# A change to a kernel

A Trainium2 kernel in Tile. Each change is traced through the code before it is run; then its result is given, and at the end why.

## The inputs

From the reference program:

~~~python
D_MODEL = 1024
BATCH = 1
SEQ = 1024
DEPTH = 2
GRID_W = 64
CTX_LEN = 256
HEAD = 64
D_RWKV = D_MODEL // 2
H_RWKV = D_RWKV // HEAD
D_CONV = D_MODEL // 4
D_FOUR = D_MODEL - D_RWKV - D_CONV
FOUR_GROUP = 64
G_FOUR = D_FOUR // FOUR_GROUP
LORA_W = 64
LORA_A = 64
LORA_G = 128
D_RWKV_IN = 3 * D_RWKV + 2 * LORA_W + 2 * LORA_A + LORA_G
RWKV_SPLITS = (D_RWKV, 2 * D_RWKV, 3 * D_RWKV, 3 * D_RWKV + LORA_W, 3 * D_RWKV + 2 * LORA_W,
               3 * D_RWKV + 2 * LORA_W + LORA_A, 3 * D_RWKV + 2 * LORA_W + 2 * LORA_A)
D_IN = D_RWKV_IN + 3 * D_CONV + D_FOUR
CONV_W = 3
N_GROUPS = 4
EXPERTS_PER_GROUP = 8
N_EXPERTS = N_GROUPS * EXPERTS_PER_GROUP
TOP_K = 2
D_EXPERT = D_MODEL // 2
MOE_BLOCK = 128
RMS_EPS = 1e-6
GN_EPS = 64e-5
kernel_name = "hybrid_rwkv7_shortconv_fourier_hmoe_dit"
_drawn_inputs = setup_inputs
def setup_inputs(seed: int = 0) -> dict:
    key = jax.random.key(seed)
    k = jax.random.split(key, 32)
    f32 = jnp.float32
    L, D = DEPTH, D_MODEL
    def nrm(i, shape, s):
        return jax.random.normal(k[i], shape, f32) * s
    return {
        "x": nrm(0, (BATCH, SEQ, D), 1.0),
        "c": nrm(1, (BATCH, D), 1.0),
        "ctx": nrm(2, (BATCH, CTX_LEN, D), 1.0),
        "c_ctx": nrm(3, (D,), 1.0),
        "ada_w": nrm(4, (L, D, 6 * D), 0.5 * D ** -0.5),
        "ada_b": nrm(5, (L, 6 * D), 0.02),
        "norm1_g": 1.0 + nrm(6, (L, D), 0.05),
        "norm2_g": 1.0 + nrm(7, (L, D), 0.05),
        "w_in": nrm(8, (L, D, D_IN), D ** -0.5),
        "mu_shift": jax.random.uniform(k[9], (L, D_RWKV_IN), f32),
        "decay_w0": jax.random.uniform(k[10], (L, 2, D_RWKV), f32, -6.0, -1.0),
        "decay_w2": nrm(11, (L, 2, LORA_W, D_RWKV), 0.5 * LORA_W ** -0.5),
        "iclr_a0": nrm(12, (L, 2, D_RWKV), 0.1),
        "iclr_a2": nrm(13, (L, 2, LORA_A, D_RWKV), 0.5 * LORA_A ** -0.5),
        "gate_g2": nrm(14, (L, LORA_G, D_RWKV), LORA_G ** -0.5),
        "k_k": 0.85 + nrm(15, (L, D_RWKV), 0.05),
        "k_a": 1.0 + nrm(16, (L, D_RWKV), 0.05),
        "r_k": nrm(17, (L, H_RWKV, HEAD), 0.1),
        "gn_w": 1.0 + nrm(18, (L, D_RWKV), 0.05),
        "gn_b": nrm(19, (L, D_RWKV), 0.02),
        "conv_w": nrm(20, (L, CONV_W, D_CONV), 0.5),
        "conv_gain": 1.0 + nrm(21, (L, D_CONV), 0.05),
        "four_gain": 1.0 + nrm(22, (L, D_FOUR), 0.05),
        "w_out": nrm(23, (L, D, D), D ** -0.5),
        "router_g_w": nrm(24, (L, D, N_GROUPS), D ** -0.5),
        "router_g_b": nrm(25, (L, N_GROUPS), 0.01),
        "router_e_w": nrm(26, (L, D, N_EXPERTS), D ** -0.5),
        "router_e_b": nrm(27, (L, N_EXPERTS), 0.01),
        "exp_gate": nrm(28, (L, N_EXPERTS, D, D_EXPERT), D ** -0.5),
        "exp_up": nrm(29, (L, N_EXPERTS, D, D_EXPERT), D ** -0.5),
        "exp_down": nrm(30, (L, N_EXPERTS, D_EXPERT, D), D_EXPERT ** -0.5),
        "final_g": 1.0 + nrm(31, (D,), 0.05),
    }
def setup_inputs(seed=0):
    import zlib
    import numpy as np
    out = dict(_drawn_inputs(seed))
    spreads = {}
    factors = {'decay_w2': 4.782,
     'iclr_a0': 5.141,
     'k_a': 2.698,
     'gn_w': 4.719,
     'gn_b': 7.865,
     'conv_gain': 3.537,
     'four_gain': 3.595,
     'router_g_b': 20.278,
     'router_e_b': 21.201,
     'norm2_g': 2.686}
    for name, (base, spread) in spreads.items():
        noise = np.random.default_rng([zlib.crc32(name.encode()), seed]).standard_normal(out[name].shape)
        drawn = base * np.exp(spread * noise) if base else spread * noise
        out[name] = __import__('jax').numpy.asarray(drawn.astype(out[name].dtype))
    for name, factor in factors.items():
        out[name] = (out[name] * factor).astype(out[name].dtype)
    return out
~~~

## The kernel

This version passes the check below. Parts that the changes do not touch are left out, as marked.

~~~python
import math
import numpy as np
from contextlib import contextmanager, nullcontext
import concourse.bass as bass
import concourse.tile as tile
import concourse.bacc as bacc
from concourse import mybir
F32 = mybir.dt.float32
F32R = mybir.dt.float32r
I32 = mybir.dt.int32
U32 = mybir.dt.uint32
AF = mybir.ActivationFunctionType
OP = mybir.AluOpType
AX = mybir.AxisListType
PSUM = bass.MemoryType.PSUM
DRAM = bass.MemoryType.DRAM
P = 128
D = 1024
L = 1024
LC = 256
T = L + LC
NT = T // P
# ... lines 23 to 28 left out
C = 64
NCH = T // C
# ... lines 31 to 42 left out
HT, HC = T // 2, NCH // 2
# ... lines 44 to 47 left out
for _n, _w in (("g1", 8), ("mu", 15), ("w0", 8), ("a0", 8), ("kk", 4), ("ka", 4), ("rk", 4), ("gnw", 4),
# ... lines 49 to 52 left out
class Pace:
    def __init__(self, tc):
        self.tc, self.points, self.left, self.later, self.last = tc, [], 0.0, [], None
        self.open = False
    HOLD = 1e9
    def go(self):
        if self.cost == self.HOLD:
            self.left = 0.0
# ... lines 61 to 64 left out
    def point(self, mm, weight):
        self.points.append((mm.ins, weight))
# ... lines 67 to 80 left out
    def feed(self, n):
        points, self.points = self.points, []
        total = sum(w for _, w in points)
        for ins, w in points:
            self.left += w * n / total
            first = True
            while self.cost is not None and self.left > self.cost / 2:
                self.left -= self.cost
# ... lines 89 to 94 left out
class K:
    def __init__(self, tc, a):
        self.tc, self.nc, self.a = tc, tc.nc, a
    def vec(self, n, i=0, w=None):
        o, ww = VOFF[n]
        return self.vt[:, o + i:o + i + (w or 1)]
# ... lines 101 to 105 left out
        return self.sp.tile(shape, dt, name="hl", bufs=NH)
# ... lines 107 to 122 left out
        before = {}
# ... lines 124 to 130 left out
    def split(self, hi, lo, src, eng=None):
        nc = self.nc
        nc.scalar.activation(hi, src, AF.Copy)
        (eng or nc.vector).tensor_tensor(lo, src, hi.bitcast(F32), op=OP.subtract)
    def consts(self, pool):
        nc, a = self.nc, self.a
        self.ident = pool.tile([P, P], F32, name="ident")
        nc.sync.dma_start(self.ident, a["ident"])
# ... lines 139 to 166 left out
    def ada(self, cols, wt, bt, ps, dst=None):
        nc, a = self.nc, self.a
        st = {}
        part = [slice(32 * q, 32 * q + 2) for q in range(2 * len(cols))]
        half = [(l, slice(c0 + q * 512, c0 + (q + 1) * 512)) for l, c0 in cols for q in range(2)]
        def loads(k):
            ws = []
            for l, c0 in cols:
                ws.append(wt())
                nc.sync.dma_start(ws[-1], a["ada_w"][l, k * P:(k + 1) * P, c0:c0 + 1024])
            if k == KD - 1:
                st["b"] = bt()
                for p, (l, cs) in zip(part, half):
                    nc.sync.dma_start(st["b"][p, :], a["ada_b"][l, cs][None, :].to_broadcast([2, 512]))
            return ws
        def work(k, ws):
            if k == 0:
                st["ps"] = ps()
            for q, p in enumerate(part):
                nc.tensor.matmul(st["ps"][p, :], self.cc[:, k, :], ws[q // 2][:, q % 2 * 512:q % 2 * 512 + 512],
                                 start=(k == 0), stop=(k == KD - 1))
# ... lines 188 to 190 left out
            for q, (p, (l, cs)) in enumerate(zip(part, half)):
                nc.vector.tensor_tensor(b[p, :], st["ps"][p, :], b[p, :], op=OP.add)
                if dst is None:
# ... lines 194 to 196 left out
                for j in range(4):
                    nc.tensor.matmul(pt[:, 2 * j:2 * j + 2], b[p, j * P:(j + 1) * P], self.ident[p, p], start=True,
                                     stop=True)
                nc.vector.tensor_copy(dst[:, 4 * q:4 * q + 4].rearrange("p q s -> p (q s)"), pt[:, :8])
        return [(lambda k=k: loads(k), lambda ws, k=k: work(k, ws)) for k in range(KD)]
    def norm_tile(self, xt, sp, n=D):
# ... lines 203 to 207 left out
        nc.scalar.activation(sd, ss, AF.Sqrt, bias=self.eps[:, 0:1], scale=1.0 / n)
        r = sp.tile([P, 1], F32, name="nrm_r")
        nc.vector.reciprocal(r, sd)
        return r
    def begin(self, l):
        tc, nc = self.tc, self.nc
        self.hp = tc.alloc_tile_pool(name="hp", bufs=1, reuse_waits="tile")
        self.hh = self.hp.tile([P, KD, T], F32R, name="hh")
        self.hl_ = self.hp.tile([P, KD, T], F32R, name="hl")
        self.n1 = tc.alloc_tile_pool(name="n1", bufs=2, reuse_waits="tile")
        self.n1p = tc.alloc_tile_pool(name="n1p", bufs=2, space=PSUM, reuse_waits="tile")
        self.am = self.n1.tile([P, 8, 2], F32, name="am", bufs=1)
        self.vt = self.vts[l]
        self.pre = {}
    def begun(self):
        self.n1p.release()
        self.n1.release()
    def weights(self, l, j):
        hp = self.hp
        wr = hp.tile([P, KD, P], F32, name="wr")
        self.nc.sync.dma_start(wr, self.a["w_in"][l, j])
        wh = hp.tile([P, KD, P], F32R, name="wh", bufs=2)
        wl = hp.tile([P, KD, P], F32R, name="wl", bufs=2)
        self.split(wh, wl, wr)
        return wh, wl
    def scales(self):
        nc = self.nc
        nc.vector.scalar_tensor_tensor(self.am, self.mc[:, 8:16], 1.0,
                                       self.vec("g1", 0, 8)[:, :, None].to_broadcast([P, 8, 2]),
                                       op0=OP.add, op1=OP.mult)
    def norm1(self, t0, xs):
        nc = self.nc
        n, w = len(xs), 1 if t0 < 2 else 0
        for k in range(KD):
            ps = self.n1p.tile([P, 512], F32, name="n1ps", bufs=4)
            for i, xn in enumerate(xs):
                nc.tensor.transpose(ps[:, i * P:(i + 1) * P], xn[:, k * P:(k + 1) * P], self.ident)
            hf = self.n1.tile([P, 512], F32, name="hf", bufs=3)
            if k % 2:
                nc.scalar.activation(hf[:, :n * P], ps[:, :n * P], AF.Identity, bias=self.mc[:, k, w:w + 1],
                                     scale=self.am[:, k, w:w + 1])
            else:
                nc.vector.tensor_scalar(hf[:, :n * P], ps[:, :n * P], self.am[:, k, w:w + 1],
                                        self.mc[:, k, w:w + 1], op0=OP.mult, op1=OP.add)
            sl = slice(t0 * P, (t0 + n) * P)
            self.split(self.hh[:, k, sl], self.hl_[:, k, sl], hf[:, :n * P], nc.gpsimd if k % 4 == 3 else None)
    def start(self, x):
        nc, tc = self.nc, self.tc
        self.begin(0)
        wp = tc.alloc_tile_pool(name="ad", bufs=2, side="right", reuse_waits="tile")
        pp = tc.alloc_tile_pool(name="adp", bufs=1, space=PSUM, reuse_waits="tile")
        w_a = lambda: wp.tile([P, 1024], F32, name="w", bufs=10)
        p_a = lambda: pp.tile([P, 512], F32, name="ps", bufs=2)
        b_a = lambda: wp.tile([P, 512], F32, name="b", bufs=2)
        mc = self.ada([(0, 0), (0, D)], w_a, b_a, p_a, self.mc)
        xs = []
        for t in range(NT):
            xt = wp.tile([P, D], F32, name="xt", bufs=NT)
            nc.sync.dma_start(xt, x[t * P:(t + 1) * P, :])
            r = self.norm_tile(xt, wp)
            nc.vector.tensor_scalar(xt, xt, r, None, op0=OP.mult)
            xs.append(xt)
            if t == 1:
                for loads, work in mc:
                    work(loads())
                self.scales()
        for j in (12, 13):
            self.pre[j] = self.weights(0, j)
        for t0, n in ((0, 2), (2, 4), (6, 4)):
            self.norm1(t0, xs[t0:t0 + n])
        for p in (pp, wp):
            p.release()
        self.begun()
    def inproj(self, l, last):
        nc, tc, a = self.nc, self.tc, self.a
        t0_, ns = (2, 1) if last else (0, 2)
        tl = slice(t0_ * P, T)
        hh, hl = self.hh, self.hl_
        sp = tc.alloc_tile_pool(name="ip", bufs=1, reuse_waits="tile")
        un = tc.alloc_tile_pool(name="un", bufs=1, side="right", reuse_waits="tile")
        pp = tc.alloc_tile_pool(name="ipp", bufs=1, space=PSUM, reuse_waits="tile")
        qp = tc.alloc_tile_pool(name="ipq", bufs=1, space=PSUM, reuse_waits="tile")
        up = tc.alloc_tile_pool(name="unp", bufs=1, space=PSUM, side="right", reuse_waits="tile")
# ... lines 291 to 298 stand in the diff
        rst = un.tile([P, HT], F32, name="rst")
        nc.vector.memset(rst, 1.0)
        nc.vector.memset(rst.rearrange("q (u t) -> q u t", t=C)[:, :, 0:1], 0.0)
        msk = un.tile([P, 2, 2, P], F32, name="msk")
        nc.sync.dma_start(msk, a["amask"])
        w2 = un.tile([P, 512], F32, name="w2")
        a2 = un.tile([P, 512], F32, name="a2")
        nc.sync.dma_start(w2, a["decay_w2"][l])
        nc.sync.dma_start(a2, a["iclr_a2"][l])
        zs = sp.tile([P, T], F32, name="zs")
        nc.gpsimd.memset(zs, 0.0)
        bk_ = [up, 2]
        def bank():
            return bk_[0].tile([P, 1024], F32, name="ps1", bufs=bk_[1])
        def project(j, use, ctx=True):
            wh, wl = self.pre.pop(j) if j in self.pre else self.weights(l, j)
            for c0, n in NCK if ctx else NCK[1:]:
                ps = None
                for k in range(KD):
                    for i, (w, h) in enumerate(((wh, hh), (wh, hl), (wl, hh))):
                        with (yield n / 512):
                            if ps is None:
                                ps = pp.tile([P, 512], F32, name="pb", bufs=2)
                                pace.open = True
                            mm = nc.tensor.matmul(ps[:, :n], w[:, k, :], h[:, k, c0:c0 + n], start=(k == 0 and i == 0),
                                                  stop=(k == KD - 1 and i == 2))
                        pace.last = mm.ins
                use(ps[:, :n], slice(c0, c0 + n))
                pace.open = False
                between()
        tags = ["X", "X", "gt", "zt", "ar", "bk"]
        def w_a():
            tags.append(tags.pop(0))
            return un.tile([P, D], F32, name=tags[-1], bufs=2 if tags[-1] == "X" else 1)
        adas, loaded = [], []
        for c0 in (2 * D, 4 * D):
            adas += self.ada([(l, c0), (l, c0 + D)], w_a, lambda: un.tile([P, 512], F32, name="kd", bufs=2),
                             lambda: qp.tile([P, 512], F32, name="pq"))
        def between():
            while adas and len(loaded) < 3:
                loads, work = adas.pop(0)
                loaded.append((work, loads()))
            if loaded:
                work, ws = loaded.pop(0)
                work(ws)
        def evac(new):
            dst = []
            def use(ps, sl):
                if not dst:
                    dst.append(new())
                nc.scalar.activation(dst[0][:, sl], ps, AF.Copy)
            return dst, use
        def times(dst):
            return lambda ps, sl: nc.vector.tensor_tensor(dst[:, sl], dst[:, sl], ps, op=OP.mult)
        def shifted(j, name, bufs=1, ctx=True):
            dst, use = evac(lambda: (un if name == "la" else sp).tile([P, T], F32, name=name, bufs=bufs))
            yield from project(j, use, ctx)
            z = dst[0]
            zl = z[:, LC:].rearrange("p (r c) -> p r c", c=64)
            sl = zs[:, LC:].rearrange("p (r c) -> p r c", c=64)
            nc.sync.dma_start(sl[0:P:4, :, 1:], zl[0:P:4, :, :-1])
            nc.sync.dma_start(sl[1:P:4, :, :-1], zl[1:P:4, :, 1:])
            nc.sync.dma_start(zs[2:P:4, LC + 64:], z[2:P:4, LC:T - 64])
            nc.sync.dma_start(zs[3:P:4, LC:T - 64], z[3:P:4, LC + 64:])
            if ctx:
                nc.sync.dma_start(zs[0:P:2, 1:LC], z[0:P:2, :LC - 1])
                nc.sync.dma_start(zs[1:P:2, :LC - 1], z[1:P:2, 1:LC])
            else:
                nc.gpsimd.memset(z[:, :LC], 0.0)
            ts = slice(0, T) if ctx else slice(LC, T)
            nc.scalar.activation(z[:, ts], z[:, ts], AF.Copy, scale=om[:, j:j + 1])
            nc.vector.scalar_tensor_tensor(z[:, ts], zs[:, ts], self.vec("mu", j), z[:, ts], op0=OP.mult, op1=OP.add)
            return z
        def norms(p, k):
            sq = sp.tile([P, T], F32, name="v")
            nc.scalar.activation(sq, k, AF.Square, scale=self.vec("kk", p))
            def late():
                ps = qp.tile([P, 512], F32, name="pl")
                for t in range(NT):
                    with pace.after() if t == 0 else nullcontext():
                        nc.tensor.matmul(ps[:, 2 * t:2 * t + 2], sq[:, t * P:(t + 1) * P], self.hsel2, start=True,
                                         stop=True)
                inv = sp.tile([P, NT, 2], F32, name="inv", bufs=2)
                invf = inv.rearrange("q t e -> q (t e)")
                nc.scalar.activation(invf, ps[:, :2 * NT], AF.Sqrt)
                nc.vector.tensor_scalar(invf, invf, 1e-12, None, op0=OP.max)
                nc.vector.reciprocal(invf, invf)
# ... lines 386 to 397 stand in the diff
        cv = lambda t, hf: t[:, hf * HT:(hf + 1) * HT].rearrange("q (c t) -> q c t", t=C)
        flat = lambda v: v.rearrange("q c t -> q (c t)")
        def gates(p, hf, d, lw, la):
            t0 = hf * HT
            hs = slice(64 * d, 64 * d + 64)
            sg = un.tile([P, HC, C], F32, name="sg")
            aa = un.tile([P, HC, C], F32, name="aa")
            for i, (w, src, dst) in enumerate(((w2, lw, sg), (a2, la, aa))):
                ps = bank().rearrange("q (h t) -> q h t", h=2)[:, :, :320]
                for q in range(2):
                    mm = nc.tensor.matmul(ps[:, q], w[hs, p * P:(p + 1) * P],
                                          src[hs, t0 + 320 * q:t0 + 320 * (q + 1)], start=True, stop=True)
# ... lines 410 to 416 stand in the diff
            Ei = un.tile([P, HC, C], F32, name="Ei")
            nc.scalar.activation(E, sg, AF.Exp, scale=-CC)
            nc.scalar.activation(Ei, sg, AF.Exp, scale=CC)
            return aa, E, Ei
        def factors(p, hf, d, r, k, kk, g, kds):
            aa, E, Ei = g
            rev = slice(None, None, -1) if d else slice(None)
# ... lines 424 to 440 stand in the diff
            else:
                nc.vector.tensor_tensor(ar[:, 0, :, 1:], kk[:, :, C - 2::-1], E[:, :, :0:-1], op=OP.mult)
# ... lines 443 to 455 stand in the diff
                ps = bank().rearrange("q (e c s t) -> q e c s t", e=2, s=2, t=C)
# ... lines 457 to 463 stand in the diff
                    mv = msk[:, d, e].rearrange("q (s t) -> q s t", s=2)
                    nc.vector.tensor_tensor(Xs[e][:, :, c0:c0 + n].rearrange("q s c t -> q c s t"), ps[:, e, :n],
                                            mv[:, None].to_broadcast([P, n, 2, C]), op=OP.mult)
            for e in range(2):
                h, o = half(e), half(1 - e)
                X = Xs[e]
                sn = "q s (n c) t -> q (s n) (c t)"
                for v, rows in ((ar[h], h), (X[o], o)):
                    nc.sync.dma_start(self.rlD[d][e][img, rows, p, :].rearrange("m q x -> q m x"),
                                      v.rearrange(sn, c=2))
                nc.sync.dma_start(self.abD[d][hf * 5:hf * 5 + 5, h, 1, p, :].rearrange("n q x -> q n x"),
                                  X[h, 1].rearrange("q (n c) t -> q n (c t)", c=2))
# ... lines 476 to 488 stand in the diff
            j0, n = u0 * 4 * HC, n * 4 * HC
            if new is None:
                gt, tmp = (un.tile([P, w], F32, name=name)[:n] for w, name in ((1024, "gt"), (256, "tmp")))
            else:
                gt = new()[:n]
                gt, tmp = gt[:, :1024], gt[:, 1024:1280]
            gt = gt.rearrange("q (i a) -> q i a", a=32)
            nc.sync.dma_start(gt, self.diag(self.gD, j0, n))
            nc.gpsimd.memset(gt.rearrange("q s t -> q (s t)")[:, 0:1024:33], 1.0)
            for j in range(30, 0, -1):
                w = 31 - j
                tv = tmp[:, :j * w].rearrange("q (i a) -> q i a", a=w)
                eng.tensor_tensor(tv, gt[:, 0:j, j:j + 1].to_broadcast([n, j, w]),
                                  gt[:, j:j + 1, j + 1:32].to_broadcast([n, j, w]), op=OP.mult)
                eng.tensor_tensor(gt[:, 0:j, j + 1:32], gt[:, 0:j, j + 1:32], tv, op=OP.add)
            def finish():
                if new is None:
                    xt = un.tile([P, 32, 32], F32, name="zt")[:n]
                    nc.scalar.activation(xt, gt.rearrange("q i a -> q a i"), AF.Copy)
                    nc.sync.dma_start(self.diag(self.gD, j0, n), gt)
                else:
                    xs = [qp.tile([P, 512], F32, name=name)[:n].rearrange("q (a i) -> q a i", i=32)
                          for name in ("pq", "pl")]
                    for x, sl in zip(xs, (slice(0, 16), slice(16, 32))):
                        nc.scalar.activation(x, gt[:, :, sl].rearrange("q i a -> q a i"), AF.Copy)
                    nc.sync.dma_start(self.diag(self.gD, j0, n), gt)
                    xt = gt
                    for x, sl in zip(xs, (slice(0, 16), slice(16, 32))):
                        nc.scalar.activation(xt[:, sl], x, AF.Copy)
                nc.sync.dma_start(self.diag(self.xD, j0, n), xt)
            return finish
        def merge(u, new, bank="pq"):
            p, hf, d = places[u]
            mt = new()
            AM = mt[:, :HC * C].rearrange("q (u t) -> q u t", t=C)
            XP = mt[:, HC * C:HC * C + HC * 32].rearrange("q (u t) -> q u t", t=32)
            ro = [(slice(64 * e, 64 * e + 32), slice(64 * e + 32, 64 * e + 64)) for e in range(2)]
            lo, hi = slice(0, 32), slice(32, 64)
            for e, (r, o) in enumerate(ro):
                m = (2 * u + e) * HC
                nc.sync.dma_start(AM[64 * e:64 * e + 64], self.mats(self.gD, m, HC))
                nc.sync.dma_start(XP[r], self.mats(self.xD, m, HC)[lo, :, lo])
            def work(ctx):
                for st in range(2):
                    pq = qp.tile([P, 512], F32, name=bank)[:, :HC * 32].rearrange("q (u t) -> q u t", t=32)
                    for c in range(HC):
                        for r, o in ro:
                            with ctx:
                                if st == 0:
                                    mm = nc.tensor.matmul(pq[o, c, :], AM[r, c, hi], XP[r, c, :], start=True, stop=True)
                                else:
                                    mm = nc.tensor.matmul(pq[r, c, :], XP[o, c, :], AM[o, c, hi], start=True, stop=True)
                            ctx = nullcontext()
                    pace.point(mm, W_MERGE)
                    for e, (r, o) in enumerate(ro):
                        if st == 0:
                            nc.scalar.activation(XP[o], pq[o], AF.Copy)
                        else:
                            nc.scalar.activation(AM[r, :, hi], pq[r], AF.Copy)
                nc.sync.dma_start(self.abD[d][hf * 5:hf * 5 + 5, :, 0, p, :].rearrange("n q x -> q n x"),
                                  AM.rearrange("q (n c) t -> q n (c t)", c=2))
            return work
        def values(p):
            zo = yield from shifted(8 + p, "v")
            nc.sync.dma_start(self.vT[p], zo)
            def late():
                for t0 in range(0, NT, 4):
                    n = min(4, NT - t0)
                    ps = qp.tile([P, 512], F32, name="pl").rearrange("q (t e d) -> q t e d", e=2, d=C)
                    for t in range(n):
                        with pace.after() if t == 0 else nullcontext():
                            nc.tensor.transpose(ps[:, t].rearrange("q e d -> q (e d)"),
                                                zo[:, (t0 + t) * P:(t0 + t + 1) * P], self.ident)
                    vt = un.tile([P, 4, 2, C], F32, name="bt", bufs=2)
                    nc.scalar.activation(vt[:, :n], ps[:, :n], AF.Copy)
                    for e in range(2):
                        nc.sync.dma_start(self.vE[e][t0 * P:(t0 + n) * P, p * C:(p + 1) * C].rearrange(
                            "(t q) d -> q t d", q=P), vt[:, :n, e, :])
            pace.defer(Q_LATE, late)
        def conv(i):
            dst, use = evac(lambda: sp.tile([P, T], F32, name="r", bufs=2))
            yield from project(17 + i, use, not last)
            z = dst[0]
            yield from project(19 + i, times(z), not last)
            y = sp.tile([P, T], F32, name="k", bufs=2)
            nc.vector.tensor_scalar(y[:, tl], z[:, tl], self.vec("cw", 2 + i), None, op0=OP.mult)
            for s0, n in SEG[1:] if last else SEG:
                nc.vector.scalar_tensor_tensor(y[:, s0 + 1:s0 + n], z[:, s0:s0 + n - 1], self.vec("cw", i),
                                               y[:, s0 + 1:s0 + n], op0=OP.mult, op1=OP.add)
                nc.vector.scalar_tensor_tensor(y[:, s0:s0 + n - 1], z[:, s0 + 1:s0 + n], self.vec("cw", 4 + i),
# ... lines 579 to 587 left out
        def conv_norm(ys):
            ys, sq = zip(*ys)
            yield from pause(Q_NORM[0])
            ps = bank()
# ... lines 592 to 595 left out
            inv = sp.tile([P, NT, 2], F32, name="inv", bufs=2).rearrange("q t e -> q (t e)")[:, t0_:NT]
            nc.scalar.activation(inv, ps[:, t0_:NT], AF.Sqrt, bias=self.eps[:, 0:1], scale=1.0 / 256)
            nc.vector.reciprocal(inv, inv)
            yield from pause(Q_NORM[1])
            for c0 in range(t0_, NT, 5):
                n = min(5, NT - c0)
                ps = bank()
                for t in range(n):
                    nc.tensor.matmul(ps[:, t * P:(t + 1) * P], inv[:, c0 - t0_ + t:c0 - t0_ + t + 1].to_broadcast([P, P]),
                                     self.ident, start=True, stop=True)
                sl = slice(c0 * P, (c0 + n) * P)
                for i in range(2):
                    nc.vector.scalar_tensor_tensor(ys[i][:, sl], ys[i][:, sl], self.vec("cg", i), ps[:, :n * P],
# ... lines 609 to 611 left out
        def spill(i):
            dst, use = evac(lambda: sp.tile([P, T], F32, name="v"))
            yield from project(21 + i, use, not last)
            nc.sync.dma_start(self.fD[i][:, tl], dst[0][:, tl])
        def fourier(i):
# ... lines 617 to 631 left out
            for t0 in range(0, nt, 4):
                ps = bank()
# ... lines 634 to 638 left out
                nc.scalar.activation(xc[:, t0:t0 + n].rearrange("q t s c -> q (t s c)"), ps[:, :256 * n], AF.Copy)
            nc.sync.dma_start(self.xcD[:, :nt, :, i * P:(i + 1) * P].rearrange("q t s c -> q (t s) c"),
                              xc[:, :nt].rearrange("q t s c -> q (t s) c"))
            ps = bank()
# ... lines 643 to 645 left out
            nc.scalar.activation(xe[:, :ns].rearrange("q s c -> q (s c)"), ps[0:1, :P * ns], AF.Copy)
# ... lines 647 to 679 left out
        units = [(p, hf, d) for p in range(2) for hf in range(2) for d in range(2)]
# ... lines 681 to 687 left out
        zt = lambda: un.tile([P, 1024], F32, name="zt")
        x2 = lambda: un.tile([P, 1024], F32, name="X", bufs=2)
        by_l = lambda: sp.tile([P, T], F32, name="lw")
        prev, merging = None, None
        for u, (p, hf, d) in enumerate(units):
# ... lines 693 to 696 left out
            g = gates(p, hf, d, *lw)
            if prev is not None:
                attn(*prev)
            if u % 2 == 0:
                kk, kds = heads(p, hf, rks[p][1], invs[p]), []
            prev = (p, hf, d) + factors(p, hf, d, *rks[p], kk, g, kds)
# ... lines 703 to 713 left out
        mg = [merge(9 + i, new, ("pq", "pl")[i % 2]) for i, new in enumerate((x2, x2, lambda: un.tile([P, 1024], F32, name="bk")))]
# ... lines 715 to 721 left out
        un.release()
# ... lines 723 to 743 left out
    def fourier2(self, last, sp, pp):
# ... lines 745 to 759 left out
        def finish(ps_u, v, m, n=2):
            d = sp.tile([P, 2, 256], F32, name="fd", bufs=2)
            if v is None:
                nc.scalar.activation(d[:m, :n].rearrange("q s c -> q (s c)"), ps_u, AF.Copy)
            else:
                nc.scalar.activation(d[:m, 1], ps_u, AF.Copy)
# ... lines 766 to 772 left out
            nc.scalar.activation(r[:m, :n], ss[:m, :n], AF.Sqrt, bias=self.eps[:m, 0:1], scale=1.0 / 256)
            nc.vector.reciprocal(r[:m, :n], r[:m, :n])
            for i in range(n):
                nc.scalar.activation(d[:m, i], d[:m, i], AF.Copy, scale=r[:m, i:i + 1])
            return d
        def middle(_):
# ... lines 779 to 791 left out
            for i in range(2):
                nc.vector.tensor_scalar(mid[:, :ns, i], ps[:, :ns, i], self.vec("fg", i), None, op0=OP.mult)
# ... lines 794 to 799 left out
        def rows(s, lt, dt):
# ... lines 801 to 815 left out
            for q in range(2):
                for i in range(2):
                    nc.tensor.transpose(pt[:, q, i], d[:, q, i * P:(i + 1) * P], self.ident)
            last = lt == n - 1
            lo = 1 if lt == 0 else 0
            w = P - lo
            fz = self.ld([P, 2, 2, P + 1], F32)
            for i in range(2):
                nc.vector.tensor_scalar(fz[:, 0, i, :P], pt[:, 0, i], self.vec("fg", i), None, op0=OP.mult)
                rv = pt[:, 1, i, P - 1:0:-1] if lo else pt[:, 1, i, ::-1]
                nc.vector.tensor_scalar(fz[:, 1, i, 1:1 + w], rv, self.vec("fg", i), None, op0=OP.mult)
# ... lines 827 to 856 left out
    def scan(self, l, last):
        nc, a = self.nc, self.a
        sp, pp = self.sc, self.scp
# ... lines 860 to 865 left out
        def half(e):
            return slice(64 * e, 64 * e + 64)
        def load(d, n):
# ... lines 869 to 871 left out
            for e in range(2):
                RL = ld([P, 2, 4, 2, C], F32)
# ... lines 874 to 877 left out
            AB = ld([P, 2, 4, 2, C], F32)
            nc.sync.dma_start(AB.rearrange("q s p c t -> q (s p c t)"), self.abD[d][hg].rearrange("q s p x -> q (s p x)"))
            ABs[d, n] = AB
            BT = ld([P, 2, 4, 2, C], F32)
# ... lines 882 to 887 left out
        def values(d, n):
            VS = self.st([P, 2, 2, 4, C], F32)
            VSs[d, n] = VS
            t0 = 2 * seq[d][n] * C
            for e in range(2):
                nc.sync.dma_start(VS[half(1 - e), :, e].rearrange("q c p d -> q c (p d)"),
                                  self.vE[e][t0:t0 + 2 * C, :].rearrange("(c q) d -> q c d", q=C))
        def step(d, n, i):
            RL, BT, AB = RLs[d, n], BTs[d, n], ABs[d, n]
# ... lines 897 to 899 left out
            VS = VSs[d, n]
            RS = pp.tile([P, 2, 4, C], F32, name="pR", bufs=2)
            YU = pp.tile([P, 2, 4, C], F32, name="pU", bufs=2)
            for p in range(4):
                for e in range(2):
                    mm = nc.tensor.matmul(RS[half(e), 0, p, :], RL[e][:, 0, p, c, :], VS[:, c, e, p, :],
                                          start=(p == 0), stop=True, skip_group_check=True)
            if read:
                for p in range(4):
                    for e in range(2):
                        mm = nc.tensor.matmul(YU[half(e), 0, p, :], RL[e][:, 1, p, c, :], VS[:, c, e, p, :],
                                              start=(p == 0), stop=False, skip_group_check=True)
            self.pace.point(mm, W_SCAN[0])
            RH = sp.tile([P, 4, C], F32, name="RH", bufs=2)
            nc.scalar.activation(RH, RS[:, 0], AF.Copy)
            for p in range(4):
                for e in range(2):
                    h = half(e)
                    mm = nc.tensor.matmul(YU[h, 1, p, :], AB[h, 0, p, c, :], RH[h, p, :],
                                          start=(p == 0 and not read), stop=True, skip_group_check=True)
            self.pace.point(mm, W_SCAN[1])
            for e in range(2):
                nc.scalar.activation(VS[half(e), c, e], YU[half(e), 1], AF.Copy, scale=-1.0)
            nxt = (n, order(d)[1]) if i == 0 else (n + 1, order(d)[0]) if n < 9 else None
            if nxt is not None:
                for p in range(4):
                    for e in range(2):
                        mm = nc.tensor.matmul(RS[half(e), 1, p, :], BT[:, c, p, e, :], VS[:, c, e, p, :],
                                              start=False, stop=True, skip_group_check=True)
                self.pace.point(mm, W_SCAN[2])
# ... lines 930 to 932 left out
                nc.vector.tensor_tensor(ST[d], tm, self.wc[d][:, :, ch:ch + 1].to_broadcast([P, 4, C]), op=OP.mult)
                nc.vector.tensor_copy(VN[half(0), nxt[1], 0], ST[d][half(0)])
                nc.scalar.activation(VN[half(1), nxt[1], 1], ST[d][half(1)], AF.Copy)
            if read:
                for p in range(4):
                    for e in range(2):
                        h = half(e)
# ... lines 940 to 942 left out
                nc.scalar.activation(yt, YU[:, 0], AF.Copy)
# ... lines 944 to 946 left out
        for d in range(2):
            for e in range(2):
                nc.gpsimd.memset(VSs[d, 0][half(e), order(d)[0], e], 0.0)
# ... lines 950 to 964 left out
    def reader(self, l):
        nc, a = self.nc, self.a
        sp, pp = self.sp, self.scp
# ... lines 968 to 971 left out
        for h in range(2):
            for p in range(4):
                hs = slice(64 * h, 64 * h + 64)
                nc.vector.tensor_scalar(blk[hs, p, hs], self.ones[hs, 0:64], self.vec("rk", p)[hs], None, op0=OP.mult)
        def readout(t, early=False):
            tk = slice(t * P, (t + 1) * P)
            pool, name = (self.pp, "pA") if early else (self.scp, "pR")
            bank = lambda: pool.tile([P, 4, P], F32, name=name, bufs=2)
            bufs = [self.ld([P, 2, 512], F32) for _ in range(2)]
            y, yb = (bufs[0][:, d].rearrange("q (e p d) -> q e p d", e=2, p=4) for d in range(2))
            for d, dst in ((0, y), (1, yb)):
                nc.sync.dma_start(dst.rearrange("q e p d -> q e (p d)"), self.yD[d][:, tk].rearrange("e q x -> q e x"))
# ... lines 984 to 996 left out
            nc.gpsimd.tensor_tensor(y, y, mean[:, :, None].to_broadcast([P, 8, C]), op=OP.subtract)
# ... lines 998 to 1000 left out
            nc.scalar.activation(var, var, AF.Sqrt, bias=self.eps[:, 1:2], scale=1.0 / C)
            nc.vector.reciprocal(var, var)
            yn = bufs[0][:, 1].rearrange("q (p e d) -> q p e d", p=4, e=2)
            for e in range(2):
                nc.vector.tensor_tensor(yn[:, :, e, :], y[:, 4 * e:4 * e + 4, :],
                                        var[:, 4 * e:4 * e + 4, None].to_broadcast([P, 4, C]), op=OP.mult)
            ps = bank()
# ... lines 1008 to 1012 left out
            ps = bank()
            for p in range(4):
                nc.tensor.transpose(ps[:, p, :], bufs[0][:, 1, p * P:(p + 1) * P], self.ident)
            for p in range(4):
                nc.scalar.activation(o[:, p, :], ps[:, p, :], AF.Identity, bias=self.vec("gnb", p),
                                     scale=self.vec("gnw", p))
            nc.vector.tensor_tensor(o, o, vv, op=OP.add)
            ps = bank()
# ... lines 1021 to 1037 left out
    def outproj(self, l, last, xin, xmid, hx, readout, ots, route):
        nc, a = self.nc, self.a
        sp, pp = self.sp, self.pp
        def row(src):
            return src[None, :].to_broadcast([P, D])
# ... lines 1043 to 1046 left out
        nc.sync.dma_start(rb, a["router_b"][l][None, :].to_broadcast([P, 36]))
# ... lines 1048 to 1062 left out
        def transposed(src, k4, hT):
            pt = self.scp.tile([P, 4, P], F32, name="pU", bufs=2)
            for k in range(4):
                kk = k4 * 4 + k
                nc.tensor.transpose(pt[:, k, :], src[:, kk * P:(kk + 1) * P], self.ident)
            nc.scalar.activation(hT[:, k4 * 4:k4 * 4 + 4], pt, AF.Copy)
# ... lines 1069 to 1079 left out
        def project(t, ot, md, i, pair, near, at):
            tk = slice(t * P, (t + 1) * P)
# ... lines 1082 to 1087 left out
            for n in range(2):
                fs = slice(n * 512, (n + 1) * 512)
# ... lines 1090 to 1105 left out
            nc.scalar.activation(r, ss, AF.Sqrt, bias=self.eps[:, 0:1], scale=1.0 / D)
# ... lines 1107 to 1139 left out
    def router(self, last, R):
        nc, a = self.nc, self.a
        sp, pp = self.sp, self.pp
# ... lines 1143 to 1146 left out
        S, ids = tl([32], "S"), tl([32], "ids")
# ... lines 1148 to 1152 left out
        def bc(v, w):
            return v.to_broadcast([P, n, w])
        def onehot(vals, w, pre):
# ... lines 1156 to 1159 left out
            ib = iob[:, None, 0:w].to_broadcast([P, n, w])
# ... lines 1161 to 1165 left out
        def route(pair, lg):
# ... lines 1167 to 1174 left out
            V.tensor_tensor(le4, Ex.rearrange("q t (g j) -> q t j g", g=4),
                            goh[:, :, None, :].to_broadcast([P, n, 8, 4]), op=OP.mult)
# ... lines 1177 to 1182 left out
            for c, oh in enumerate((oh1, oh2)):
                V.tensor_tensor(M[:, c].rearrange("q t (g j) -> q t g j", g=4),
                                goh[:, :, :, None].to_broadcast([P, n, 4, 8]),
                                oh[:, :, None, :].to_broadcast([P, n, 4, 8]), op=OP.mult)
# ... lines 1187 to 1190 left out
            nc.tensor.matmul(rk, self.ones, S[:, None].to_broadcast([P, n, 32]), start=True, stop=False)
# ... lines 1192 to 1222 left out
            for c in range(2):
                t2 = tl([n, 32], "t2", bufs=2)
                V.tensor_tensor(t2, M[:, c], io[:, None, 0:32].to_broadcast([P, n, 32]), op=OP.mult)
# ... lines 1226 to 1240 left out
        def finish():
# ... lines 1242 to 1252 left out
            V.tensor_tensor(c9, cnt[:, :, None].to_broadcast([P, 32, 9]), thr[:, None, :].to_broadcast([P, 32, 9]),
# ... lines 1254 to 1264 left out
            V.tensor_tensor(xq, oe[:, None, :].to_broadcast([P, NOV, 32]),
                            io[:, 0:NOV, None].to_broadcast([P, NOV, 32]), op=OP.is_le)
# ... lines 1267 to 1274 left out
            for c in range(2):
                r, e = ra[:, c, t0:], ea[:, c, t0:]
                b9 = tl([m, 9], "b9")
                V.tensor_tensor(b9, r.to_broadcast([P, m, 9]), thr[:, None, :].to_broadcast([P, m, 9]), op=OP.is_ge)
# ... lines 1279 to 1281 left out
                V.tensor_tensor(eq, e.to_broadcast([P, m, 32]), io[:, None, 0:32].to_broadcast([P, m, 32]), op=OP.is_equal)
                V.tensor_tensor(eq, eq, os_[:, None, :].to_broadcast([P, m, 32]), op=OP.mult)
# ... lines 1284 to 1306 left out
    def experts(self, l, hx, yb, R, finish, xmid, t0):
        nc, tc, a = self.nc, self.tc, self.a
        sp, pp = self.sp, self.pp
# ... lines 1310 to 1328 left out
        def cut(x, *pieces, pool=None):
            for i in pieces:
                w = x.w[i // 2][:, i % 2]
                hi, lo = (self.hl(list(w.shape), F32R) for _ in range(2))
                self.split(hi, lo, w, nc.gpsimd if i == pool else None)
                x.cut[i] = hi, lo
        def turn(x, k4):
# ... lines 1336 to 1338 left out
            for k in range(4):
                kk = k4 * 4 + k
                nc.tensor.transpose(pt[:, k, :], x.xg[:, kk * P:(kk + 1) * P], self.ident)
            self.split(x.xT[0][:, k4 * 4:k4 * 4 + 4], x.xT[1][:, k4 * 4:k4 * 4 + 4], pt)
        PASS = ((0, 0), (0, 1), (1, 0))
        def up(x, h):
# ... lines 1345 to 1348 left out
            for k in range(2):
                kk = 2 * h + k
                for o, w in ((x.g, gw), (x.u, uw)):
                    for i, (xi, wi) in enumerate(PASS):
                        nc.tensor.matmul(o, x.xT[xi][:, kk, :], w[wi][:, k, :], start=(kk == 0 and i == 0),
                                         stop=(kk == KD - 1 and i == 2))
# ... lines 1355 to 1359 left out
        def turned(x):
            pt = pp.tile([P, 4, P], F32, name="pm")
            x.h = self.wk([P, 2, 4, P], F32R)
            for f2 in (slice(0, 2), slice(2, 4)):
                for f in range(f2.start, f2.stop):
                    nc.tensor.transpose(pt[:, f, :], x.s[:, f * P:(f + 1) * P], self.ident)
# ... lines 1366 to 1374 left out
        def out(x):
            o = self.wk([P, D], F32)
            for n in range(2):
                nc.scalar.activation(o[:, n * 512:(n + 1) * 512], x.y[n], AF.Copy)
# ... lines 1379 to 1477 left out
    def combine(self, l, last, xmid, yb, R, xout, xts):
        nc, a = self.nc, self.a
        sp, sb = self.n1, self.sb
# ... lines 1481 to 1483 left out
        def row(src):
            r = self.xg()
            nc.sync.dma_start(r, src[None, :].to_broadcast([P, D]))
# ... lines 1487 to 1489 left out
        for t in range(2 if last else 0, NT):
# ... lines 1491 to 1496 left out
            tk = slice(t * P, (t + 1) * P)
# ... lines 1498 to 1502 left out
            nc.scalar.activation(y0, y0, AF.Copy, scale=R["gate"][:, t, 0:1])
# ... lines 1504 to 1509 left out
            nc.scalar.activation(r, ss, AF.Sqrt, bias=self.eps[:, 0:1], scale=1.0 / D)
# ... lines 1511 to 1521 left out
def dft(n, scale):
    k = np.arange(n)
    ang = 2 * np.pi * ((k[:, None] * k[None, :]) % n) / n
    return (np.cos(ang) * scale), (np.sin(ang) * scale)
def host(inputs):
    f = lambda v: np.ascontiguousarray(np.asarray(v), dtype=np.float32)
    I = {k: np.asarray(v) for k, v in inputs.items()}
# ... lines 1529 to 1546 left out
    A['ident'] = np.eye(128, dtype=np.float32)
# ... lines 1548 to 1561 left out
    I = {k: np.asarray(v) for k, v in inputs.items()}
# ... lines 1563 to 1576 left out
    I = {k: np.asarray(v) for k, v in inputs.items()}
# ... lines 1578 to 1590 left out
def trace(tc, a, out):
# ... lines 1592 to 1625 left out
    for l in range(DEPTH):
# ... lines 1627 to 1673 left out
        if last:
            k.n1 = tc.alloc_tile_pool(name="n1", bufs=2, reuse_waits="tile")
# ... lines 1676 to 1698 left out
~~~

## The check

Each version is built for the chip and then run in the instruction-level simulator with its race detector on. The run must end, and the outputs must be finite and agree with the reference within bounds. A version can fail by a data race, a semaphore race, a deadlock, NaN or inf, wrong values, a read of memory that it has not written, or a refusal by the build. The simulator fills memory that was never written with NaN and refuses most reads of bytes that still belong to an earlier tile. Tile gives a tile its slot at its first write; tiles of one tag take their slots in the order in which the code first writes them, while other ready work may be reordered; a deadlock over slots is found when the kernel is built. The race detector takes semaphore waits and drains, with what follows from them, as order. Queue order serves between TensorE's matmuls and transposes, except in the row-tile case below; on another engine it does not order a compute instruction's write after an earlier compute instruction's read, whatever the distance. It also counts as data races, when nothing orders them, two engines on one PSUM bank and 32-partition quadrant, reads included; two matmuls from different row tiles of one tiling mode into one bank and quadrant; and two Pool instructions in which different Q7 cores both read or both write the same 16 partitions, the cores being counted from each operand's start partition. A wait on an engine's compute instruction covers its earlier compute instructions. Most reads of SBUF or PSUM bytes last written under another tensor's name are refused, padding included.

## Change 1, to the kernel above

~~~diff
--- before.py
+++ after.py
@@ -291,8 +291,10 @@
         pace = Pace(tc)
         om = sp.tile([P, 15], F32, name="om")
         nc.vector.tensor_scalar(om, self.vec("mu", 0, 15), -1.0, 1.0, op0=OP.mult, op1=OP.add)
+        hka = sp.tile([P, 4], F32, name="hka")
+        nc.vector.tensor_scalar(hka, self.vec("ka", 0, 4), 0.5, None, op0=OP.mult)
         oka = sp.tile([P, 4], F32, name="oka")
-        nc.vector.tensor_scalar(oka, self.vec("ka", 0, 4), -1.0, 1.0, op0=OP.mult, op1=OP.add)
+        nc.vector.tensor_scalar(oka, self.vec("ka", 0, 4), -0.5, 1.0, op0=OP.mult, op1=OP.add)
         wah = sp.tile([P, 2, 8], F32, name="wah")
         nc.vector.tensor_scalar(wah[:, 0], self.vec("w0", 0, 8), 0.5, None, op0=OP.mult)
         nc.vector.tensor_scalar(wah[:, 1], self.vec("a0", 0, 8), 0.5, None, op0=OP.mult)
@@ -386,12 +388,12 @@
                 invs.append(inv)
             pace.defer(Q_LATE, late)
         def heads(p, hf, k, inv):
-            kk = un.tile([P, HT], F32, name="kk", bufs=2)
-            nc.gpsimd.tensor_copy(kk.rearrange("q (t e d) -> q t e d", e=2, d=64),
-                                 inv[:, 5 * hf:5 * hf + 5, :, None].to_broadcast([P, 5, 2, 64]))
+            kk = un.tile([P, HT], F32, name="kk")
             ps = bank()
             for t in range(5):
-                nc.tensor.matmul(ps[:, t * P:(t + 1) * P], kk[:, t * P:(t + 1) * P], self.ident, start=True, stop=True)
+                for e in range(2):
+                    nc.tensor.matmul(ps[64 * e:64 * e + 64, t * P:(t + 1) * P],
+                                     inv[:, 5 * hf + t, e:e + 1].to_broadcast([P, 64]), self.ident, start=True, stop=True)
             nc.vector.scalar_tensor_tensor(kk, k[:, hf * HT:(hf + 1) * HT], self.vec("kk", p), ps[:, :HT],
                                            op0=OP.mult, op1=OP.mult)
             return kk.rearrange("q (c t) -> q c t", t=C)
@@ -410,7 +412,8 @@
                 pace.point(mm, W_GATE[i])
                 nc.scalar.activation(flat(dst).rearrange("q (h t) -> q h t", h=2), ps, AF.Tanh,
                                      bias=wah[:, i, 4 * d + p:4 * d + p + 1], scale=0.5)
-                nc.vector.tensor_scalar(dst, dst, 0.5, 0.5, op0=OP.mult, op1=OP.add)
+                if i == 0:
+                    nc.scalar.activation(dst, dst, AF.Copy, bias=0.5, scale=0.5)
             rev = slice(None, None, -1) if d else slice(None)
             nc.vector.tensor_tensor_scan(flat(sg)[:, rev], rst, flat(sg)[:, rev], 0.0, op0=OP.mult, op1=OP.add)
             E = un.tile([P, HC, C], F32, name="E")
@@ -424,17 +427,16 @@
             e0 = 0 if d else C - 1
             nc.vector.tensor_copy(self.wc[d][:, p, hf * HC:(hf + 1) * HC], E[:, :, e0])
             kd = un.tile([P, HC, C], F32, name="kd", bufs=2)
-            nc.scalar.activation(kd, aa, AF.Identity, bias=oka[:, p:p + 1], scale=self.vec("ka", p))
+            nc.scalar.activation(kd, aa, AF.Identity, bias=oka[:, p:p + 1], scale=hka[:, p:p + 1])
             nc.vector.tensor_tensor(kd, kd, cv(k, hf), op=OP.mult)
             kds.append(kd)
-            nc.vector.tensor_tensor(aa, aa, Ei, op=OP.mult)
+            nc.vector.scalar_tensor_tensor(aa, aa, 1.0, Ei, op0=OP.add, op1=OP.mult)
             ar = un.tile([P, 2, HC, C], F32, name="ar")
-            bk = un.tile([P, HC, 2, C], F32, name="bk")
-            lo, hi = slice(0, 64), slice(64, 128)
-            nc.gpsimd.tensor_tensor(bk[hi, :, 0, :], kd[hi], Ei[hi], op=OP.mult)
-            nc.gpsimd.tensor_tensor(bk[hi, :, 1, :], kk[hi, :, rev], aa[hi, :, rev], op=OP.mult)
-            nc.vector.tensor_tensor(bk[lo, :, 1, :], kd[lo], Ei[lo], op=OP.mult)
-            nc.vector.tensor_tensor(bk[lo, :, 0, :], kk[lo, :, rev], aa[lo, :, rev], op=OP.mult)
+            bk = un.tile([P, HC, 3, C], F32, name="bk")
+            for e in range(2):
+                h = slice(64 * e, 64 * e + 64)
+                nc.vector.tensor_tensor(bk[h, :, 2 - 2 * e], kd[h], Ei[h], op=OP.mult)
+            nc.vector.scalar_tensor_tensor(bk[:, :, 1], kk[:, :, rev], 0.5, aa[:, :, rev], op0=OP.mult, op1=OP.mult)
             if d == 0:
                 nc.vector.tensor_tensor(ar[:, 0, :, 1:], kk[:, :, 1:], E[:, :, :C - 1], op=OP.mult)
                 nc.vector.tensor_copy(ar[:, 0, :, 0:1], kk[:, :, 0:1])
@@ -443,13 +445,14 @@
                 nc.vector.tensor_copy(ar[:, 0, :, 0:1], kk[:, :, C - 1:C])
             nc.vector.tensor_tensor(ar[:, 1], cv(r, hf), E, op=OP.mult)
             if len(kds) == 2:
-                nc.gpsimd.tensor_tensor(kds[0], kds[0], kds[1], op=OP.add)
-                nc.gpsimd.tensor_tensor(kds[0], kds[0], cv(r, hf), op=OP.mult)
+                nc.vector.tensor_tensor(kds[0], kds[0], kds[1], op=OP.add)
+                nc.vector.tensor_tensor(kds[0], kds[0], cv(r, hf), op=OP.mult)
                 nc.sync.dma_start(self.prD[p][:, hf * HT:(hf + 1) * HT], flat(kds[0]))
             return ar, bk
         def attn(p, hf, d, ar, bk):
             GR = ((0, 5), (5, 5))
             half = lambda e: slice(64 * e, 64 * e + 64)
+            left = lambda e, c: bk[half(e), c, 1 - e:3 - e].rearrange("q s t -> q (s t)")
             img = slice(hf * HC, (hf + 1) * HC)
             Xs = [un.tile([P, 2, HC, C], F32, name="X", bufs=2) for _ in range(2)]
             for c0, n in ((0, 4), (4, 3), (7, 3)):
@@ -457,7 +460,7 @@
                 for c in range(n):
                     for e in range(2):
                         h = half(e)
-                        mm = nc.tensor.matmul(ps[:, e, c], bk[h, c0 + c].rearrange("q s t -> q (s t)"), ar[h, :, c0 + c, :],
+                        mm = nc.tensor.matmul(ps[:, e, c], left(e, c0 + c), ar[h, :, c0 + c, :],
                                               start=True, stop=True)
                 pace.point(mm, W_ATTN)
                 for e in range(2):
@@ -476,13 +479,15 @@
                 m = (2 * place[p, hf, d] + e) * HC
                 nc.sync.dma_start(self.mats(self.gD, m, HC), X[h, 0])
             for c0, n in GR:
-                ps = bank()
+                ps = bank().rearrange("q (e c d) -> q e c d", e=2, d=C)
                 for c in range(n):
-                    mm = nc.tensor.transpose(ps[:, c * P:(c + 1) * P], bk[:, c0 + c].rearrange("q s t -> q (s t)"),
-                                             self.ident)
+                    for e in range(2):
+                        h = half(e)
+                        mm = nc.tensor.matmul(ps[:, e, c], left(e, c0 + c), self.ident[h, h], start=True, stop=True)
                 pace.point(mm, W_ATTN)
                 bt = un.tile([P, 5, P], F32, name="bt", bufs=2)
-                nc.scalar.activation(bt[:, :n].rearrange("q c t -> q (c t)"), ps[:, :n * P], AF.Copy)
+                nc.scalar.activation(bt[:, :n].rearrange("q c (e d) -> q c e d", e=2),
+                                     ps[:, :, :n].rearrange("q e c d -> q c e d"), AF.Copy)
                 ch = slice(hf * HC + c0, hf * HC + c0 + n)
                 nc.sync.dma_start(self.btD[d][ch, :, p, :].rearrange("c q x -> q c x"), bt[:, :n])
         def inverse(u0, n, eng, new=None):
~~~

### Trace

1. Hunks in order.
- H1: new SBUF tile `hka` [P,4] = 0.5·ka; `oka` becomes 1 − 0.5·ka.
- H2: `kk` drops to the pool default of one slot. The GpSimd broadcast copy goes. Ten matmuls write `bank()` halves from a broadcast view of `inv`.
- H3: the 0.5·x+0.5 step moves to ScalarE and applies only to `sg`; `aa` keeps the raw tanh.
- H4: `kd` is scaled by `hka`. `aa` becomes (aa+1)·Ei. `bk` grows to [P,HC,3,C] and is written by VectorE only.
- H5: the two `kds` ops move from GpSimd to VectorE; new view `left`.
- H6: the attention matmul takes `left(e, c0+c)` as stationary operand.
- H7: one full transpose per chunk becomes two matmuls on 64-partition halves. The `ps` view and the `bt` copy are re-indexed.

2. Constants. T = 1280, C = 64, NCH = 20, HT = 640, HC = 10. `bank()` is [P,1024] F32, 4096 bytes per partition, so two banks: columns 0..511 and 512..1023.

3. H1, H3, H4: is the algebra kept? Let t be the tanh output, so the old gate was a = 0.5t+0.5.
- Old `kd` factor: ka·a + 1 − ka = 0.5·ka·t + 1 − 0.5·ka. New: `hka`·t + `oka`, the same expression.
- Old aa·Ei·kk = (0.5t+0.5)·Ei·kk. New: (kk·0.5)·((t+1)·Ei), equal.
- `kd` reads `aa` before the in-place update, as the code order gives, and Tile tracks that hazard.
- `hka` is written at the top of `inproj`, before any `factors` call.
- `sg` gets 0.5·x+0.5 through `AF.Copy, bias=0.5, scale=0.5`. The Trainium skill, "ScalarE: Activation LUTs", says that scale and bias may be immediates. Whether the builder accepts a float bias on Copy is not printed, and nothing is concluded from it.

4. H2: does `ps` hold the same matrix? Old: out[m,n] = kk[n, t·128+m] = inv[n, 5hf+t, m//64]. New: the stationary operand is [128,64] with a zero step, and out[64e+m, n] = inv[n, 5hf+t, e], which is equal.
- t=0 writes columns 0..127, t=3 writes 384..511 (bank 0), t=4 writes 512..639 (bank 1). No output crosses a bank.
- Both operands span partitions 0..127, so there is one row tile. e=0 and e=1 are column tiles on quadrants 0-1 and 2-3.
- Each matmul has `start=True, stop=True` and nothing accumulates. All 128×640 elements read by `ps[:, :HT]` are written.
- The `scalar_tensor_tensor` has one PSUM tensor input and does not read `kk`, so the removed copy leaves no unwritten read.

5. H2: can one `kk` slot deadlock? `heads` runs at u = 0, 2, 4, 6. The `kk` of u=0 is read by `factors` at u=0 and u=1. `attn` takes only `ar` and `bk`. The next write, at u=2, follows all those readers in code order, and they do not depend on it. The printed loop gives no cycle. Lines 693-696, 703-713, 715-721 and 723-743 are left out.

6. H4: is every `bk` byte that is read also written? e=0 writes slot 2 on partitions 0..63, e=1 writes slot 0 on 64..127, and slot 1 is written on all 128.
- `left(0,c)` reads slots 1:3 on 0..63, giving (kk·aa, kd·Ei). The old low order was slot 0 = kk·aa, slot 1 = kd·Ei, a match.
- `left(1,c)` reads slots 0:2 on 64..127, giving (kd·Ei, kk·aa), the old high order.
- Low slot 0 and high slot 2 are never written and never read.
- The SBUF inputs of each VectorE op start on the same partition.
- Tag "bk" held at least 5120 bytes (the other users take 4096) and now holds 7680, up 2560. `kk` frees 2560. Net growth is `hka` alone.

7. H5: the `kds` ops have both inputs at partition 0 in SBUF, legal on VectorE. They follow the `ar[:, 1]` write and precede the `prD` DMA, which Tile orders after them. The Pool dependences vanish with the Pool instructions.

8. H6: which banks do the two row tiles use? The view is `"q (e c s t) -> q e c s t", e=2, s=2, t=C`, so c = 1024/(2·2·64) = 4 and e steps 512 columns. e=0 (rows 0..63) writes bank 0, and e=1 (rows 64..127) writes bank 1. Groups of 4, 3, 3 chunks fit in c<4. The row tiles stay in separate banks; only the stationary address changed.

9. H7: do the two row tiles meet in one bank? The view is `"q (e c d) -> q e c d", e=2, d=C`, so c = 1024/(2·64) = 8 and e steps 512 columns.
- c=0: e=0 writes columns 0..63, e=1 writes 512..575.
- c=2: 128..191 and 640..703.
- c=4, the last: 256..319 and 768..831.
- Row tile 0 always writes bank 0 and row tile 64 always writes bank 1, on all four quadrants. The Trainium skill, "PSUM — Partial Sum Buffer", says that different row tiles must not write one bank together; this view keeps them apart within the tile.
- Across tiles: the tag has two slots in the printed default. A slot's next writer waits for the ScalarE or VectorE read of the previous tile, which itself waited on that tile's matmuls. In `gates`, the matmuls of one tile share the row slice `hs`.
- The old transposes used all 128 rows; no explicit wait is removed with them.

10. H7: values and coverage. `left` is [64,128] on `h`, and `self.ident[h, h]` is a 64×64 identity on the same partitions. out[m,j] = left[j,m], so ps[m,e,c,j] = bk value at partition 64e+j, position m. The old transpose gave ps[m, c·128+64e+j] from the same element, by the slot match of step 6. The copy maps ps[q,e,c,d] to bt[q,c,64e+d], which reproduces the old `bt`. It reads `:n` = 5 chunks of each half, all written; chunks 5..7 are not read. An fp32 matmul against an identity may round differently from a transpose, at a level well below a layout error. One ScalarE instruction reads both banks after all ten matmuls, and no other engine uses that tile.

11. Weighing. The algebra, layouts, coverage, slots and space all close on printed lines. The riskiest new access is the pair of row-tile matmuls into one `bank()` tile in H7. It is closed by `ps = bank().rearrange("q (e c d) -> q e c d", e=2, d=C)`, which puts each half in its own bank. The remaining doubts are builder acceptance of the float bias on Copy and slot order in the omitted lines, neither of which is shown to fail. The version is expected to pass.

Verdict before the run: it passes the check (chance of passing: 72 in 100).

### Result

The version passed the check. It also gave the right result on a Trainium2 chip.

## Why change 1 passed

A near version failed with a data race:

~~~text
PsumBankConflict: PSUM bank conflict (core 0): PE WRITE(ps1_1493) and the earlier PE WRITE(ps1_1493) both use PSUM bank 4, partitions 0-31, and nothing orders them: the earlier instruction is PE instruction #735 and engine PE is only synchronized with PE instructions through #722. PSUM collision: two Tensor Engine matmuls from different row tiles (stationary operands at SBUF partitions 0 and 64, tiling mode 64x128) write the same PSUM bank quadrant (partitions 0-127 and 0-127) without ordering. The PE array runs different row tiles of one tiling mode concurrently; on trn2 this is NRT error 1004 (PSUM_COLLISION) at 4 or more fp32 columns per matmul and silently wrong sums at 1-2 columns.
[cut]
~~~

From that version to this one:

~~~diff
--- before.py
+++ after.py
@@ -480,13 +480,13 @@
                 nc.sync.dma_start(self.mats(self.gD, m, HC), X[h, 0])
             for c0, n in GR:
-                ps = bank()
+                ps = bank().rearrange("q (e c d) -> q e c d", e=2, d=C)
                 for c in range(n):
                     for e in range(2):
                         h = half(e)
-                        mm = nc.tensor.matmul(ps[:, c * P + 64 * e:c * P + 64 * e + 64], left(e, c0 + c),
-                                              self.ident[h, h], start=True, stop=True)
+                        mm = nc.tensor.matmul(ps[:, e, c], left(e, c0 + c), self.ident[h, h], start=True, stop=True)
                 pace.point(mm, W_ATTN)
                 bt = un.tile([P, 5, P], F32, name="bt", bufs=2)
-                nc.scalar.activation(bt[:, :n].rearrange("q c t -> q (c t)"), ps[:, :n * P], AF.Copy)
+                nc.scalar.activation(bt[:, :n].rearrange("q c (e d) -> q c e d", e=2),
+                                     ps[:, :, :n].rearrange("q e c d -> q c e d"), AF.Copy)
                 ch = slice(hf * HC + c0, hf * HC + c0 + n)
                 nc.sync.dma_start(self.btD[d][ch, :, p, :].rearrange("c q x -> q c x"), bt[:, :n])
~~~

The riskiest place is the pair of identity matmuls in `attn` that replaced the full transpose. `left(e, c0 + c)` and `self.ident[h, h]` start at partition 0 for e=0 and at 64 for e=1, so they are different row tiles, and both write all 128 PSUM partitions.

The rule is in the message and in the Trainium skill, "PSUM — Partial Sum Buffer", which agree: different row tiles of one tiling mode must not write one bank and quadrant unordered. By the check's rules, TensorE queue order does not order them.

The near version wrote `ps[:, c * P + 64 * e:c * P + 64 * e + 64]`. At c=0 that is columns 0..63 and 64..127, both in the first 512-column bank. That fits the message: two PE writes of `ps1_1493` in bank 4, stationary operands at partitions 0 and 64, tiling mode 64x128. The message prints no source lines, but the two versions differ only in this loop, and the version that moves the two halves into separate banks has no race, so this loop holds the pair.

The passing line is `ps = bank().rearrange("q (e c d) -> q e c d", e=2, d=C)`. With 1024 columns c is 8 and e steps 512: e=0 writes columns 0..319, e=1 writes 512..831, one bank each. The re-indexed `AF.Copy` restores the old `bt` layout. The old transpose used all 128 rows, a single row tile.

The trace in hindsight. Step 9 decided it: c = 8, a stride of 512 columns for e, and last-trip columns 256..319 and 768..831 all recount. Step 10 closed the `bt` layout. The pass settles the doubts left in steps 3, 5 and 11: the builder accepted the float bias on `AF.Copy`, and one `kk` slot gave no deadlock. Step 5 rested on left-out loop lines and on the default slot count of `un`; its u = 0, 2, 4, 6 counts only the `units` that are printed, while `merge(9 + i, ...)` indexes `places` up to 11, so the left-out lines may add units, to which the same order of writes and reads would apply; step 9's cross-tile point rested on the printed `bk_ = [up, 2]` staying in force through left-out lines.

To carry over. When one 128-row transpose or matmul is split into matmuls of one tiling mode whose operands start at partitions 0 and 64 and whose outputs share a PSUM quadrant, compute each half's output columns and check that the two halves land in different 512-column PSUM banks, unless a wait or an explicit drain orders them. Then check that the evacuating copy is re-indexed to the new layout.
